# A change to a kernel

A Trainium2 kernel in raw Bass. Each change is traced through the code before it is run; then its result is given, and at the end why.

## The inputs

From the reference program:

~~~python
D_MODEL = 2048
BATCH = 1
SEQ = 256
DEPTH = 1
DEC_BATCH = 8
DEC_SEQ = 4
PAST_LEN = 2048
PAGE_SIZE = 128
MIX_WIDTH = D_MODEL
MLSTM_WIDTH = MIX_WIDTH // 2
MLSTM_HEADS = 4
MLSTM_HEAD_DIM = MLSTM_WIDTH // MLSTM_HEADS
MLSTM_CHUNK = 64
SSM_WIDTH = MIX_WIDTH - MLSTM_WIDTH
SSM_GROUP = 16
SSM_GROUPS = SSM_WIDTH // SSM_GROUP
SSM_STATE = 64
PLE_DIM = 256
PEER_HEADS = 8
PEER_KEYS = 128
PEER_EXPERTS = PEER_KEYS * PEER_KEYS
PEER_TOPK = 16
PEER_KEY_DIM = 128
PEER_BLOCK = 128
EPS = 1e-6
OFF_Q = 0
OFF_K = OFF_Q + MLSTM_WIDTH
OFF_V = OFF_K + MLSTM_WIDTH
OFF_O = OFF_V + MLSTM_WIDTH
OFF_I = OFF_O + MLSTM_WIDTH
OFF_F = OFF_I + MLSTM_HEADS
OFF_U = OFF_F + MLSTM_HEADS
IN_COLS = OFF_U + SSM_WIDTH
kernel_name = 'hymba_mlstm_s5_peer_decode_step'
~~~

The reference program's inputs, by name, type and shape:

~~~text
x_prompt: float32 [1, 256, 2048]
x_sample: float32 [8, 4, 2048]
state_mlstm_C: float32 [1, 8, 4, 256, 256]
state_mlstm_n: float32 [1, 8, 4, 256]
state_mlstm_m: float32 [1, 8, 4]
state_ssm_re: float32 [1, 8, 64, 64]
state_ssm_im: float32 [1, 8, 64, 64]
p_prompt: float32 [1, 1, 256, 256]
p_sample: float32 [1, 8, 4, 256]
norm_mix: float32 [1, 2048]
w_in: float32 [1, 2048, 5128]
b_igate: float32 [1, 4]
b_fgate: float32 [1, 4]
mlstm_norm: float32 [1, 1024]
ssm_A_re: float32 [1, 64, 64]
ssm_A_im: float32 [1, 64, 64]
ssm_B_re: float32 [1, 64, 64, 16]
ssm_B_im: float32 [1, 64, 64, 16]
ssm_C_re: float32 [1, 64, 16, 64]
ssm_C_im: float32 [1, 64, 16, 64]
ssm_D: float32 [1, 64, 16]
ssm_log_dt: float32 [1, 64]
w_glu: float32 [1, 1024, 1024]
b_glu: float32 [1, 1024]
w_out: float32 [1, 2048, 2048]
norm_ffn: float32 [1, 2048]
peer_w_q: float32 [1, 2048, 1024]
peer_keys: float32 [1, 8, 2, 128, 64]
peer_u: float32 [1, 16384, 2048]
peer_v: float32 [1, 16384, 2048]
norm_ple: float32 [1, 2048]
w_ple_gate: float32 [1, 2048, 2048]
w_ple_proj: float32 [1, 256, 2048]
norm_final: float32 [2048]
~~~

## The kernel

This version passes the check below. Parts that the changes do not touch are left out, as marked.

~~~python
from contextlib import ExitStack
import math
# ... lines 3 to 8 stand in the diff
AX = mybir.AxisListType
P = 128
D = 2048
KD = D // P
TP, NB, NS = 256, 8, 4
TS = NB * NS
T = TP + TS
TOK = [(0, 128), (128, 128), (256, TS)]
H, DH = 4, 256
MW = H * DH
G, SP_, GC = 64, 64, 16
NJ = G * SP_ // P
CH = 16
NCH = TP // CH
PH, PK, TK = 8, 128, 16
PLE = 256
EPS = 1e-6
WB = 256
# ... lines 27 to 29 left out
O_Z = 2 * NJ * T
O_U = O_Z + 32 * T
O_MIX = O_U + 8 * T
O_EX = O_MIX + 16 * T
# ... lines 34 to 42 stand in the diff
    def do(self, ins, sem=None):
        s = self.chain if sem is None else sem
        ins.then_inc(s, 1)
        self.n[s.name] = self.n.get(s.name, 0) + 1
        self.open[s.name] = s
    def settle(self):
        for name, s in self.open.items():
            n = self.n[name]
            if self.per is not None:
                i, per = self.per
                self.eng.wait_ge(s, i * per.get(name, 0) + n)
            else:
                self.eng.wait_ge(s, n)
        self.open = {}
    def loop(self, i, per):
        self.per, self.at = (i, per), dict(self.n)
    def leave(self, trips):
        per = self.per[1]
        for name, n in self.n.items():
            assert n - self.at.get(name, 0) == per.get(name, 0), (name, n - self.at.get(name, 0))
            self.n[name] = self.at.get(name, 0) + trips * per.get(name, 0)
        self.per = None
def build(nc, ins, outs):
# ... lines 66 to 79 stand in the diff
        ones = sb("ones", [P, P])
        iota = sb("iota", [P, P])
        gv = sb("gv", [P, 88])
        rstd = sb("rstd", [P, T])
        rs = sb("rs", [P, T])
        gel = sb("gel", [P, 2, T])
# ... lines 86 to 90 left out
        par = ex3[:, 0, 200:208]
# ... lines 92 to 97 stand in the diff
            if len(shape) == 2:
                ap = ap.rearrange("p (a b) -> p a b", b=shape[1])
            elif len(shape) == 3:
                ap = ap.rearrange("p (a b c) -> p a b c", b=shape[1], c=shape[2])
            return ap
# ... lines 103 to 105 left out
        zT = wk(O_Z, 32, T)
        uT = wk(O_U, 8, T)
        mix = wk(O_MIX, 16, T)
# ... lines 109 to 125 left out
        ds = bass.ds
# ... lines 127 to 135 left out
        def pe_linear(pe, name, rhs):
            base, nb, kt = STREAM[name]
            def blk(i, s, first):
                pe.wait_ge(sem(f"w_in{s}"), 16 * (base // 2 + 1) + i * 16)
                for c in range(2):
                    if not first:
                        pe.wait_ge(sem("mm_freed"), i * 4 + (2 * base + 2 * s + c - 3))
                    for k in range(kt):
                        m = pe.matmul(ps[2 * s + c][:, 0:T],
                                      ring[:, s, k * WB + c * P:k * WB + (c + 1) * P], rhs[:, k, :],
                                      start=(k == 0), stop=(k == kt - 1))
                    m.then_inc(sem("mm_done"), 1)
            i0 = 0
            if base == 0:
                blk(0, 0, True)
                blk(0, 1, True)
                i0 = 1
            with pe.Fori(i0, nb // 2) as i:
                blk(i, 0, False)
                blk(i, 1, False)
        def act_norm(act, n):
            for q in range(4):
                o_act.do(act.activation(nT[:, 4 * q:4 * q + 4, :], hT[:, 4 * q:4 * q + 4, :], ACT.Square),
# ... lines 159 to 172 stand in the diff
            o.settle()
            o.do(v.tensor_tensor(t, r, r, ALU.mult))
            o.settle()
            o.do(v.scalar_tensor_tensor(t, t, -0.5, x, ALU.mult, ALU.mult))
# ... lines 177 to 182 stand in the diff
            Ar, Ai, dre, th, mag, sn, sh, k, c, t, are, aim, fre, fim = R[:14]
# ... lines 184 to 325 left out
        CR = [wk(4096 * i, NB, 2, DH) for i in range(2)]
# ... lines 327 to 342 left out
        hb, hsq = r4[:, 0:2, :], r4[:, 2:4, :]
# ... lines 344 to 402 left out
            pe.wait_ge(sem("mm_freed"), 2 * (STREAM["glu"][0] + 4))
# ... lines 404 to 493 left out
        def act_mlstm(act, o):
# ... lines 495 to 507 left out
            for g in range(12):
                arr, rest = divmod(g, 6)
                i, half = divmod(rest, 2)
# ... lines 511 to 519 left out
            for h in range(H):
# ... lines 521 to 530 left out
                o.do(act.activation(hsq, hb, ACT.Square), sem("hsq_done"))
                act.wait_ge(sem("hms_ready"), h + 1)
# ... lines 533 to 538 stand in the diff
            v.wait_ge(sem("ml_in"), 32)
# ... lines 540 to 554 left out
            first = r4[:, :, TP:T:NS]
# ... lines 556 to 577 left out
            for i in range(3):
                for h in range(H):
                    n = TOK[i][1]
                    a = ktok[0:n, i, h * DH:(h + 1) * DH]
# ... lines 582 to 587 stand in the diff
                if h >= 2:
                    v.wait_ge(sem("num_done"), 2 * (h - 1))
                for i, (lo, hi, t0) in enumerate(((0, 256, 0), (256, 384, 128), (384, 416, TP))):
                    n = TOK[i][1]
                    o.do(v.tensor_scalar(S[0:n, lo:hi], r5[0:n, h, t0:t0 + hi - lo], cols[0:n, 4 * i + h:4 * i + h + 1],
                                         0.0, ALU.subtract, ALU.max), sem("sarg_ready") if i == 2 else None)
# ... lines 594 to 623 left out
                for b in range(NB):
                    v.wait_ge(sem("cn_done"), NB * h + b + 1)
                    cs = CR[h % 2][:, b].rearrange("p a b -> p (a b)")
# ... lines 627 to 631 left out
                o.do(v.tensor_tensor(ncol[:, 1:9, h, :], ntmp, ps[5][:, 2:18].rearrange("p (a b) -> p a b", b=2),
                                     ALU.add), sem("nc_read"))
                v.wait_ge(sem("hss_done"), h + 1)
                o.do(v.tensor_scalar(rs[:], ps[1][:, 0:T], 1.0 / DH, EPS, ALU.mult, ALU.add), sem("hms_ready"))
                v.wait_ge(sem("hsd_ready"), h + 1)
                newton(v, o, rstd[:], rs[:], r7[:, 0, :])
                for e in range(2):
                    o.do(v.scalar_tensor_tensor(hb[:, e, :], hb[:, e, :], gv[:, 64 + 2 * h + e:65 + 2 * h + e], rstd[:],
                                                ALU.mult, ALU.mult))
# ... lines 641 to 648 stand in the diff
        scr = wk(4352, 3, 16 * PK)
        tv = wk(10496, 16, TK)
        ti = work[:, 10752:11008].bitcast(U32).rearrange("p (a b) -> p a b", b=TK)
# ... lines 652 to 660 left out
# ... lines 661 to 708 stand in the diff
# ... lines 709 to 731 left out
            with pe.Fori(1, NP_) as i:
# ... lines 733 to 800 stand in the diff
                    act.wait_ge(sem("scr_done"), 4 * i + b + 1)
                    dst = scr[0:n, i, :].rearrange("p (h c k) -> p h c k", c=2, k=PK)[:, 4 * (b // 2):4 * (b // 2) + 4, b % 2, :]
                    o.do(act.copy(dst, ps[b][0:n, 0:512].rearrange("p (h k) -> p h k", k=PK)), sem("scr_copied"))
# ... lines 804 to 809 left out
            for q in range(3):
                o.do(act.copy(ex3[:, q, :], ps[4 + q][:, 0:T]), sem("ex3_copied"))
            with act.Fori(0, NP_) as i:
                o.loop(i, {"g_copied": 2})
                for s in range(2):
                    act.wait_ge(sem("g_done"), i * 2 + (s + 1))
# ... lines 816 to 851 stand in the diff
                o.settle()
                def best16(src, m, val, idx):
                    for half in range(2):
# ... lines 855 to 903 left out
            with v.Fori(1, NP_) as i:
                o.loop(i, {"oh_ready": 2, "dve_own": 14})
                for s in range(2):
                    onehots(i, s, False)
# ... lines 908 to 942 stand in the diff
# ... lines 943 to 946 left out
# ... lines 947 to 965 stand in the diff
# ... lines 966 to 968 left out
        def pe_tail(pe):
            pe.wait_ge(sem("p_in"), 48)
            pe.wait_ge(sem("pv_added"), 16)
            for i, (t0, n) in enumerate(TOK):
                for c in range(2):
                    m = pe.transpose(ps[c][:, t0:t0 + n], pN[0:n, i, c * P:(c + 1) * P], ident[0:n, 0:n])
            m.then_inc(sem("pt_done"), 1)
            pe_norm(pe, 2)
# ... lines 977 to 992 stand in the diff
                        pe.wait_ge(sem("e_copied"), c - 1)
# ... lines 994 to 996 left out
# ... lines 997 to 1005 stand in the diff
# ... lines 1006 to 1009 left out
                for j in range(4):
# ... lines 1011 to 1037 stand in the diff
                i, q = divmod(g, 4)
                n = TOK[i][1]
# ... lines 1040 to 1057 stand in the diff
                n = TOK[i][1]
# ... lines 1059 to 1062 left out
        def _(sp):
            for i, (t0, n) in enumerate(TOK):
                src = ins["x_prompt"][0, t0:t0 + n, :] if i < 2 else ins["x_sample"].rearrange("b s d -> (b s) d")
                sp.dma_start(xin[0:n, i, :], src).then_inc(sem(f"x_in{i}"), 16)
            v = sem("vec_in")
            at = 0
# ... lines 1069 to 1076 left out
            def weights(name, src, c0):
                base, nb, kt = STREAM[name]
                w = src.rearrange("(k p) n -> p k n", p=P)
                first = 0
                if base == 0:
                    for s in range(2):
                        sp.dma_start(ring[:, s, 0:kt * WB].rearrange("p (k n) -> p k n", n=WB),
                                     w[:, :, c0 + s * WB:c0 + (s + 1) * WB]).then_inc(sem(f"w_in{s}"), 16)
                    first = 1
                with sp.Fori(first, nb // 2) as i:
                    for s in range(2):
                        sp.wait_ge(sem("mm_done"), i * 4 + 2 * (base + s) - 2)
                        sp.dma_start(ring[:, s, 0:kt * WB].rearrange("p (k n) -> p k n", n=WB),
                                     w[:, :, ds(i * (2 * WB) + (c0 + s * WB), WB)]).then_inc(sem(f"w_in{s}"), 16)
            w_in = ins["w_in"][0]
            s5 = sem("s5_in")
            for q, name in enumerate(AB):
                sp.dma_start(r32[0:NJ, q, :], ins[name][0].rearrange("(j g) p -> j (g p)", g=2)).then_inc(s5, 16)
            sp.dma_start(dtr[0:NJ, :], ins["ssm_log_dt"][0].rearrange("(j g) -> j g", g=2)).then_inc(s5, 16)
            for q, name in enumerate(("re", "im")):
                sp.dma_start(Bn[q], ins[f"ssm_B_{name}"][0].rearrange("(j g) p c -> (g p) j c", g=2)).then_inc(s5, 16)
                sp.dma_start(Cn[q], ins[f"ssm_C_{name}"][0].rearrange("(u r) c p -> (r c) u p", r=8)).then_inc(s5, 16)
# ... lines 1099 to 1102 left out
            weights("u", w_in, 4 * MW + 8)
# ... lines 1104 to 1111 stand in the diff
        def _(pool):
# ... lines 1113 to 1141 left out
        def _(pe):
# ... lines 1143 to 1157 left out
            pe.wait_ge(sem("n_ready"), KD)
# ... lines 1159 to 1177 left out
            for g in range(8):
                src, q, half = [Bbd, Cbd][g // 4], (g // 2) % 2, g % 2
# ... lines 1180 to 1191 left out
            pe.wait_ge(sem("mm_freed"), 8)
# ... lines 1193 to 1220 left out
            pe_linear(pe, "glu", uT)
# ... lines 1222 to 1231 stand in the diff
        def _(act):
            o_act.eng = act
# ... lines 1234 to 1247 left out
            def copy_tiles(name, dst, fn=None):
                base, nb, kt = STREAM[name]
                def one(i, b, peeled=False):
                    act.wait_ge(sem("mm_done"), i * 4 + (2 * base + b + 1))
                    src = ps[b][:, 0:T]
                    d = dst[:, b, :] if peeled else dst[:, ds(i * 4 + b, 1), :]
                    if not peeled:
                        src = src.unsqueeze(1)
                    o.do(act.copy(d, src), sem("mm_freed"))
# ... lines 1257 to 1269 left out
            for g in range(8):
                dst = [BT, CT][g // 4][(g // 2) % 2]
                half = g % 2
# ... lines 1273 to 1285 left out
            o.do(act.copy(sout[:, 2:6, :], ps[7][:, 0:512].rearrange("p (a b) -> p a b", b=P)), sem("sout_ready"))
            o.do(act.activation(zT[:, 24:32, :], zT[:, 24:32, :], ACT.Sigmoid), sem("og_ready"))
            base = STREAM["glu"][0]
            for c in range(8):
                act.wait_ge(sem("mm_done"), 2 * base + c + 1)
                if c >= 2:
                    act.wait_ge(sem("glu_ready"), c - 1)
# ... lines 1293 to 1300 stand in the diff
        def _(v):
# ... lines 1302 to 1318 left out
            for u in range(8):
                v.wait_ge(sem("y_done"), u + 1)
                o.do(v.scalar_tensor_tensor(uT[:, u, :], uT[:, u, :], gv[:, 80 + u:81 + u], ps[4 + u % 2][:, 0:T],
                                            ALU.mult, ALU.add), sem("y_sum"))
            base = STREAM["glu"][0]
            for c in range(8):
# ... lines 1325 to 1340 stand in the diff
        "p_prompt", "p_sample", "norm_mix", "w_in", "b_igate", "b_fgate", "mlstm_norm", "ssm_A_re", "ssm_A_im",
        "ssm_B_re", "ssm_B_im", "ssm_C_re", "ssm_C_im", "ssm_D", "ssm_log_dt", "w_glu", "b_glu", "w_out", "norm_ffn",
# ... lines 1343 to 1346 left out
def kernel(**inputs):
# ... lines 1348 to 1351 left out
    arrays, ins = {}, {}
    for name in _INS:
        a = np.ascontiguousarray(inputs[name])
        arrays[f"in_{name}"] = a
        ins[name] = nc.dram_tensor(f"in_{name}", a.shape, mybir.dt.from_np(a.dtype), kind="ExternalInput").ap()
# ... lines 1357 to 1360 left out
~~~

## The check

Each version is built for the chip and then run in the instruction-level simulator with its race detector on. The run must end, and the outputs must be finite and agree with the reference within bounds. A version can fail by a data race, a semaphore race, a deadlock, NaN or inf, wrong values, a read of memory that it has not written, or a refusal by the build. The simulator fills memory that was never written with NaN and refuses most reads of bytes that still belong to an earlier tile.

## Change 1, to the kernel above

~~~diff
--- before.py
+++ after.py
@@ -3,6 +3,7 @@
 import concourse.bass as bass
 from concourse import mybir
 F32 = mybir.dt.float32
+F32R = mybir.dt.float32r
 U32 = mybir.dt.uint32
 ALU = mybir.AluOpType
 ACT = mybir.ActivationFunctionType
@@ -34,9 +35,13 @@
 WORK = P * T
 assert O_EX + 8 * T == WORK
 STREAM, _n = {}, 0
-for _name, _blocks, _kt in (("u", 4, KD), ("z", 16, KD), ("glu", 4, 8), ("out", 8, KD), ("wq", 4, KD)):
+for _name, _blocks, _kt in (("u", 4, KD), ("z", 16, KD), ("glu", 4, 8)):
     STREAM[_name] = (_n, _blocks, _kt)
     _n += _blocks
+TRIPLE, _n = {}, 0
+for _name, _tiles in (("out", KD), ("wq", 8), ("U", PK), ("gate", KD)):
+    TRIPLE[_name] = (_n, _tiles)
+    _n += _tiles
 class Own:
     def __init__(self, eng, chain):
         self.eng, self.chain, self.n, self.open, self.per = eng, chain, {}, {}, None
@@ -66,14 +71,17 @@
     ctx = ExitStack()
     with ctx:
         def sb(name, shape, dt=F32):
-            return ctx.enter_context(nc.sbuf_tensor(name, shape, dt))
+            base = nc.sbuf_base
+            t = ctx.enter_context(nc.sbuf_tensor(name, shape, dt))
+            sb_at[name] = -(-base // 32) * 32
+            return t
+        sb_at = {}
         sems = {}
         def sem(name):
             if name not in sems:
                 sems[name] = ctx.enter_context(nc.semaphore(name))
             return sems[name]
-        hT = sb("hT", [P, KD, T])
-        nT = sb("nT", [P, KD, T])
+        low = sb("low", [P, 2 * KD * T])
         ring = sb("ring", [P, 2, 4096])
         work = sb("work", [P, WORK])
         ident = sb("ident", [P, P])
@@ -92,6 +100,23 @@
         gb8 = ex3[0:8, 0, 208:209]
         rows8 = ex3[0:8, 1, :]
         ps = [ctx.enter_context(nc.psum_tensor(f"ps{i}", [P, 512], F32)) for i in range(8)]
+        low_at, ring_at, work_at = sb_at["low"], sb_at["ring"], sb_at["work"]
+        def alias(name, at, *shape, dt=F32R):
+            return nc.alloc_sbuf_tensor_at(name, [P, *shape], dt, offset=at)[:]
+        hT = low[:, 0:KD * T].rearrange("p (k t) -> p k t", t=T)
+        nT = low[:, KD * T:2 * KD * T].rearrange("p (k t) -> p k t", t=T)
+        mix_h = alias("mix_h", work_at + 4 * (O_Z + 8 * T), KD, T)
+        mix_l = alias("mix_l", work_at + 4 * O_MIX, KD, T)
+        ffn_h = alias("ffn_h", low_at + 4 * KD * T, KD, T)
+        ffn_l = alias("ffn_l", low_at, KD, T)
+        ple_h = alias("ple_h", work_at + 4 * 24000, KD, T)
+        ple_l = alias("ple_l", work_at + 4 * (24000 + KD * T), KD, T)
+        natural = [ring[:, 0, 2048 * s:2048 * s + 2048] for s in range(2)]
+        part_h = alias("part_h", ring_at + 16384, 4, 512)
+        part_l = alias("part_l", ring_at + 16384 + 8192, 4, 512)
+        act_h = alias("act_h", low_at + 4 * KD * T, 2, T)
+        act_l = alias("act_l", low_at + 4 * KD * T + 8 * T, 2, T)
+        spill = nc.dram_tensor("spill", [P, KD * T], F32).ap()
         def wk(off, *shape):
             n = math.prod(shape)
             ap = work[:, off:off + n]
@@ -159,14 +184,31 @@
                          sem("sq_done"))
             act.wait_ge(sem("ms_ready"), n + 1)
             o_act.do(act.activation(rstd[:], rs[:], ACT.Sqrt), sem("sd_ready"))
-        def dve_norm(v, o, n):
+        def dve_norm(v, o, n, high=None, lo=None):
             v.wait_ge(sem("ss_done"), n + 1)
             o.do(v.tensor_scalar(rs[:], ps[7][:, 0:T], 1.0 / D, EPS, ALU.mult, ALU.add), sem("ms_ready"))
             v.wait_ge(sem("sd_ready"), n + 1)
             newton(v, o, rstd[:], rs[:], gel[:, 0, :])
+            if high is not None and n == 1:
+                v.wait_ge(sem("h_spilled"), 16)
+            def lower(k):
+                v.wait_ge(sem("n_high"), (n - 1) * KD + k + 1)
+                o.do(v.tensor_tensor(lo[:, k, :], gel[:, k % 2, :], high[:, k, :].bitcast(F32), ALU.subtract),
+                     sem("n_ready"))
             for k in range(KD):
-                o.do(v.scalar_tensor_tensor(nT[:, k, :], hT[:, k, :], gv[:, 16 * n + k:16 * n + k + 1], rstd[:],
-                                            ALU.mult, ALU.mult), sem("n_ready"))
+                to = nT[:, k, :] if high is None else gel[:, k % 2, :]
+                if high is not None and k >= 2:
+                    v.wait_ge(sem("n_ready"), n * KD + k - 1)
+                o.do(v.scalar_tensor_tensor(to, hT[:, k, :], gv[:, 16 * n + k:16 * n + k + 1], rstd[:],
+                                            ALU.mult, ALU.mult), sem("n_ready" if high is None else "n_full"))
+                if high is not None and k:
+                    lower(k - 1)
+            if high is not None:
+                lower(KD - 1)
+        def act_norm_high(act, o, n, high):
+            for k in range(KD):
+                act.wait_ge(sem("n_full"), (n - 1) * KD + k + 1)
+                o.do(act.copy(high[:, k, :], gel[:, k % 2, :]), sem("n_high"))
         def newton(v, o, r, x, t):
             o.settle()
             o.do(v.reciprocal(r, r))
@@ -177,6 +219,80 @@
             o.settle()
             o.do(v.scalar_tensor_tensor(r, t, 1.5, r, ALU.add, ALU.mult))
             o.settle()
+        def in_pairs(eng, name, quarter, evac, per=None, o=None):
+            base, n = TRIPLE[name]
+            ev = evac or (lambda i, c, s: None)
+            lead = 1 if base == 0 else 0
+            quarter(0, 0, 0, 0 if base == 0 else 9)
+            if lead:
+                quarter(0, 1, 1, 1)
+                ev(0, 0, 0)
+                quarter(0, 2, 0, 9)
+                ev(0, 1, 1)
+            with eng.Fori(lead, n // 2 - 1) as i:
+                if o is not None:
+                    o.loop(i, per)
+                quarter(i, 1, 1, 9)
+                ev(i, 0, 0)
+                quarter(i, 2, 0, 9)
+                ev(i, 1, 1)
+                if o is not None:
+                    o.leave(n // 2 - 1 - lead)
+            e = n // 2 - 1
+            quarter(e, 1, 1, 9)
+            ev(e, 0, 0)
+            ev(e, 1, 1)
+        def tiles(sp, name, src):
+            base, n = TRIPLE[name]
+            lead = 0
+            if base == 0:
+                sp.wait_ge(sem("mm_done"), 2 * (STREAM["glu"][0] + STREAM["glu"][1]))
+                for s in range(2):
+                    sp.dma_start(natural[s].rearrange("p (k n) -> p k n", n=P), src(0, s)).then_inc(sem(f"nat_in{s}"), 16)
+                lead = 1
+            with sp.Fori(lead, n // 2) as i:
+                for s in range(2):
+                    sp.wait_ge(sem("low_done"), i * 8 + 4 * (base + s - 1))
+                    sp.dma_start(natural[s].rearrange("p (k n) -> p k n", n=P), src(i, s)).then_inc(sem(f"nat_in{s}"), 16)
+        def three(pe, bank, slot, k, rhs_h, rhs_l, start, stop):
+            j = (k % 4) * P
+            w_h, w_l = part_h[:, slot, j:j + P], part_l[:, slot, j:j + P]
+            pe.matmul(bank, w_h, rhs_h, start=start, stop=False)
+            pe.matmul(bank, w_h, rhs_l, start=False, stop=False)
+            return pe.matmul(bank, w_l, rhs_h, start=False, stop=stop)
+        def pe_quarter(pe, name, i, c, s, q, head, rhs_h, rhs_l):
+            base, _ = TRIPLE[name]
+            pe.wait_ge(sem("low_done"), i * 8 + (4 * (base + c) + q + 1))
+            if q == 0 and head > 1:
+                pe.wait_ge(sem("tile_freed"), i * 2 + (base + c - 1))
+            for k in range(4 * q, 4 * q + 4):
+                m = three(pe, ps[4 + s][:, 0:T], q, k, rhs_h[:, k, :], rhs_l[:, k, :], k == 0, k == KD - 1)
+            m.then_inc(sem("q_used"), 1)
+        def pe_triple(pe, name, rhs_h, rhs_l):
+            def quarter(i, c, s, head):
+                for q in range(4):
+                    pe_quarter(pe, name, i, c, s, q, head, rhs_h, rhs_l)
+            in_pairs(pe, name, quarter, None)
+        def high_parts(act, o, name, evac, per):
+            base, _ = TRIPLE[name]
+            def quarter(i, c, s, head):
+                act.wait_ge(sem(f"nat_in{s}"), i * 16 + 16 * ((base + c) // 2 + 1))
+                for q in range(4):
+                    if head > 0:
+                        act.wait_ge(sem("q_used"), i * 8 + (4 * (base + c) + q - 3))
+                    o.do(act.copy(part_h[:, q, :], natural[s][:, 512 * q:512 * q + 512]), sem("high_done"))
+            in_pairs(act, name, quarter, evac, {"high_done": 8, **per}, o)
+            o.open = {}
+        def low_parts(v, o, name, bank, evac, per):
+            base, _ = TRIPLE[name]
+            def quarter(i, c, s, head):
+                for q in range(4):
+                    v.wait_ge(sem("high_done"), i * 8 + (4 * (base + c) + q + 1))
+                    src = natural[s][:, 512 * q:512 * q + 512] if bank is None else bank(q)
+                    o.do(v.tensor_tensor(part_l[:, q, :], src, part_h[:, q, :].bitcast(F32), ALU.subtract),
+                         sem("low_done"))
+            in_pairs(v, name, quarter, evac, {"low_done": 8, **per}, o)
+            o.open = {}
         o_act = Own(None, sem("act_own"))
         def dve_s5_setup(v, o):
             R = [r32[0:NJ, q, :] for q in range(16)]
@@ -533,6 +649,13 @@
                 o.do(act.activation(rstd[:], rs[:], ACT.Sqrt), sem("hsd_ready"))
             act.wait_ge(sem("nrow_done"), 1)
             o.do(act.copy(nrow[0:72, :], ps[5][0:72, 0:P]), sem("nrow_copied"))
+        def split_mix(v, o, c0, n, name):
+            o.settle()
+            for c in range(c0, c0 + n):
+                o.do(v.tensor_copy(mix_h[:, c, :], mix[:, c, :]))
+            o.settle()
+            for c in range(c0, c0 + n):
+                o.do(v.tensor_tensor(mix_l[:, c, :], mix[:, c, :], mix_h[:, c, :].bitcast(F32), ALU.subtract), sem(name))
         def dve_mlstm(v, o):
             v.wait_ge(sem("mm_done"), 2 * (STREAM["z"][0] + STREAM["z"][1]))
             v.wait_ge(sem("ln_ready"), 1)
@@ -582,6 +705,7 @@
                     s = sem("col_copied") if (i, h) == (0, 0) else sem("kw_ready") if (i, h) == (2, H - 1) else None
                     o.do(v.tensor_scalar(a, a, cols[0:n, 12 + 4 * i + h:13 + 4 * i + h], DH ** -0.5, ALU.mult, ALU.mult), s)
             o.settle()
+            split_mix(v, o, 8, 8, "ys_split")
             v.wait_ge(sem("n0_copied"), 1)
             for h in range(H):
                 S, hs = S_[h % 2], h % 2
@@ -641,8 +765,8 @@
                 o.settle()
                 v.wait_ge(sem("og_ready"), 1)
                 for e in range(2):
-                    o.do(v.tensor_tensor(mix[:, 2 * h + e, :], hb[:, e, :], zT[:, 24 + 2 * h + e, :], ALU.mult),
-                         sem("hm_ready"))
+                    o.do(v.tensor_tensor(mix[:, 2 * h + e, :], hb[:, e, :], zT[:, 24 + 2 * h + e, :], ALU.mult))
+                split_mix(v, o, 2 * h, 2, "hm_ready")
         qpT = wk(0, 8, T)
         keyn = wk(2304, 16, 64)
         keyT = wk(3328, PH, PK)
@@ -661,48 +785,50 @@
         dense = wk(0, P, T)
         ohA = [ring[:, 1, 512 * s:512 * s + 512].rearrange("p (a b) -> p a b", b=P) for s in range(2)]
         ohB = [ring[:, 1, 1024 + 512 * s:1536 + 512 * s].rearrange("p (a b) -> p a b", b=P) for s in range(2)]
-        uN = [ring[:, 0, 2048 * s:2048 * s + 2048] for s in range(2)]
-        uX = [ring[:, 1, 2048 * s:2048 * s + 2048] for s in range(2)]
-        vR = [ring[:, s // 2, 2048 * (s % 2):2048 * (s % 2) + 2048] for s in range(4)]
         u_v = ins["peer_u"][0].rearrange("(a b) d -> a b d", b=PK)
         v_v = ins["peer_v"][0].rearrange("(a b) d -> a b d", b=PK)
-        WQ_END = 2 * sum(STREAM["wq"][:2])
+        WQ_END = sum(TRIPLE["wq"])
+        UB = TRIPLE["U"][0]
+        vh = alias("v_high", ring_at + 16384, 2, 1024)
+        vl = alias("v_low", ring_at + 16384 + 8192, 2, 1024)
         NP_ = 36
         def sp_peer(sp):
-            sp.wait_ge(sem("mm_done"), 2 * STREAM["wq"][0])
+            sp.wait_ge(sem("q_used"), 4 * KD)
             sp.dma_start(keyn, ins["peer_keys"][0].rearrange("h c k d -> k (h c) d")).then_inc(sem("key_in"), 16)
-            sp.wait_ge(sem("mm_done"), WQ_END)
+            sp.wait_ge(sem("low_done"), 4 * WQ_END)
             for s in range(2):
-                sp.dma_start(uN[s], u_v[:, s, :]).then_inc(sem(f"u_in{s}"), 16)
+                sp.dma_start(natural[s], u_v[:, s, :]).then_inc(sem(f"nat_in{s}"), 16)
             with sp.Fori(1, PK // 2) as i:
                 for s in range(2):
-                    sp.wait_ge(sem("ut_done"), i * 8 + (4 * s - 4))
-                    sp.dma_start(uN[s], u_v[:, ds(i * 2 + s, 1), :].rearrange("a b d -> a (b d)")).then_inc(
-                        sem(f"u_in{s}"), 16)
-            sp.wait_ge(sem("d_done"), PK)
+                    sp.wait_ge(sem("turned"), i * 8 + (4 * s - 4))
+                    sp.dma_start(natural[s], u_v[:, ds(i * 2 + s, 1), :].rearrange("a b d -> a (b d)")).then_inc(
+                        sem(f"nat_in{s}"), 16)
+            sp.wait_ge(sem("turned"), 4 * PK)
             for half in range(2):
                 cs = slice(half * 1024, half * 1024 + 1024)
                 first = 0
                 if half == 0:
-                    for s in range(4):
-                        sp.dma_start(vR[s].rearrange("p (a b) -> p a b", a=2), v_v[:, 2 * s:2 * s + 2, cs]).then_inc(
+                    for s in range(2):
+                        sp.dma_start(natural[s].rearrange("p (a b) -> p a b", a=2), v_v[:, 2 * s:2 * s + 2, cs]).then_inc(
                             sem(f"v_in{s}"), 16)
+                    sp.wait_ge(sem("q_used"), 4 * (UB + PK))
+                    sp.dma_start(low[:, 0:KD * T], spill).then_inc(sem("h_back"), 16)
                     first = 1
-                with sp.Fori(first, 16) as i:
-                    for s in range(4):
-                        sp.wait_ge(sem("v_done"), i * 4 + (64 * half + s - 3))
-                        sp.dma_start(vR[s].rearrange("p (a b) -> p a b", a=2), v_v[:, ds(i * 8 + 2 * s, 2), cs]).then_inc(
+                with sp.Fori(first, 32) as i:
+                    for s in range(2):
+                        sp.wait_ge(sem("vl_done"), i * 4 + (128 * half + 2 * s - 2))
+                        sp.dma_start(natural[s].rearrange("p (a b) -> p a b", a=2), v_v[:, ds(i * 4 + 2 * s, 2), cs]).then_inc(
                             sem(f"v_in{s}"), 16)
         def pe_peer(pe):
             pe.wait_ge(sem("key_in"), 16)
             for g in range(2):
                 for j in range(4):
                     h = 4 * g + j
-                    m = pe.transpose(ps[4 + g][:, j * P:(j + 1) * P], keyn[:, 2 * h:2 * h + 2, :].rearrange("p a b -> p (a b)"),
+                    m = pe.transpose(ps[g][:, j * P:(j + 1) * P], keyn[:, 2 * h:2 * h + 2, :].rearrange("p a b -> p (a b)"),
                                      ident[:])
                 m.then_inc(sem("key_done"), 1)
             pe.wait_ge(sem("key_copied"), 2)
-            pe.wait_ge(sem("mm_freed"), WQ_END)
+            pe.wait_ge(sem("tile_freed"), WQ_END)
             for i, (t0, n) in enumerate(TOK):
                 for g in range(2):
                     if i:
@@ -733,68 +859,56 @@
                 for s in range(2):
                     spread(i, s, False)
             pe.wait_ge(sem("g_copied"), 2 * NP_)
-            def turn(n2, s, off, first):
-                pe.wait_ge(sem(f"u_in{s}"), n2 * 16 + 16)
+            def turn(i, c, s, q, first=False):
+                if q == 0:
+                    pe.wait_ge(sem(f"nat_in{s}"), i * 16 + 16 * ((UB + c) // 2 + 1))
+                if not first:
+                    pe.wait_ge(sem("low_done"), i * 8 + (4 * (UB + c) + q - 3))
+                for j in range(4):
+                    k = 4 * q + j
+                    m = pe.transpose(ps[q][:, j * P:(j + 1) * P], natural[s][:, k * P:(k + 1) * P], ident[:])
+                m.then_inc(sem("turned"), 1)
+            def dots(i, c, s, last=False):
                 for q in range(4):
-                    if not first:
-                        pe.wait_ge(sem(f"ut_copied{q % 2}"), n2 * 4 + (2 * s - 2 + q // 2 + 1))
-                    for j in range(4):
-                        k = 4 * q + j
-                        m = pe.transpose(ps[q][:, j * P:(j + 1) * P], uN[s][:, k * P:(k + 1) * P], ident[:])
-                    m.then_inc(sem("ut_done"), 1)
-            def dots(n2, s, first):
-                for q in range(2):
-                    pe.wait_ge(sem(f"ut_copied{q}"), n2 * 4 + (2 * s + 2))
-                if not first:
-                    pe.wait_ge(sem("gelu_done"), n2 * 2 + (s - 1))
-                for k in range(KD):
-                    m = pe.matmul(ps[4 + s][:, 0:T], uX[s][:, k * P:(k + 1) * P], nT[:, k, :],
-                                  start=(k == 0), stop=(k == KD - 1))
-                m.then_inc(sem("d_done"), 1)
-            turn(0, 0, 0, True)
-            turn(0, 1, 0, False)
-            dots(0, 0, True)
-            turn(1, 0, 0, False)
-            dots(0, 1, True)
-            with pe.Fori(1, PK // 2 - 1) as i:
-                turn(i, 1, 0, False)
-                dots(i, 0, False)
-                turn(i + 1, 0, 0, False)
-                dots(i, 1, False)
-            e = PK // 2 - 1
-            turn(e, 1, 0, False)
-            dots(e, 0, False)
-            dots(e, 1, False)
-            pe.wait_ge(sem("act_ready"), PK)
-            pe.wait_ge(sem("gelu_done"), PK)
+                    if q < 2:
+                        turn(i, c, s, q + 2)
+                    elif not last:
+                        turn(i, c + 1, 1 - s, q - 2)
+                    pe_quarter(pe, "U", i, c, s, q, 9, ffn_h, ffn_l)
+            turn(0, 0, 0, 0, True)
+            turn(0, 0, 0, 1, True)
+            with pe.Fori(0, PK // 2 - 1) as i:
+                dots(i, 0, 0)
+                dots(i, 1, 1)
+            dots(PK // 2 - 1, 0, 0)
+            dots(PK // 2 - 1, 1, 1, True)
+            pe.wait_ge(sem("tile_freed"), UB + PK)
             for half in range(2):
                 if half:
                     pe.wait_ge(sem("pv_added"), 8)
-                def four(i, kind):
-                    for s in range(4):
-                        pe.wait_ge(sem(f"v_in{s}"), i * 16 + (256 * half + 16))
-                        for b in range(2):
-                            for c in range(8):
-                                m = pe.matmul(ps[c][:, 0:T], vR[s][:, b * 1024 + c * P:b * 1024 + (c + 1) * P],
-                                              work[:, ds(i * (8 * T) + (2 * s + b) * T, T)],
-                                              start=(kind == 0 and s == 0 and b == 0),
-                                              stop=(kind == 2 and s == 3 and b == 1))
+                def pair(i, kind):
+                    for s in range(2):
+                        pe.wait_ge(sem("vl_done"), i * 2 + (128 * half + s + 1))
+                        pe.wait_ge(sem("al_done"), i * 2 + (128 * half + s + 1))
+                        st_, sp_ = kind == 0 and s == 0, kind == 2 and s == 1
+                        for c in range(8):
+                            w_h, w_l = vh[:, s, c * P:(c + 1) * P], vl[:, s, c * P:(c + 1) * P]
+                            pe.matmul(ps[c][:, 0:T], w_h, act_h[:, s, :], start=st_, stop=False)
+                            pe.matmul(ps[c][:, 0:T], w_h, act_l[:, s, :], start=False, stop=False)
+                            m = pe.matmul(ps[c][:, 0:T], w_l, act_h[:, s, :], start=False, stop=sp_)
                         m.then_inc(sem("v_done"), 1)
-                four(0, 0)
-                with pe.Fori(1, 15) as i:
-                    four(i, 1)
-                four(15, 2)
+                pair(0, 0)
+                with pe.Fori(1, PK // 2 - 1) as i:
+                    pair(i, 1)
+                pair(PK // 2 - 1, 2)
         def act_peer(act, o):
-            base, nb, _k = STREAM["wq"]
-            with act.Fori(0, nb // 2) as i:
-                o.loop(i, {"mm_freed": 4})
-                for b in range(4):
-                    act.wait_ge(sem("mm_done"), i * 4 + (2 * base + b + 1))
-                    o.do(act.copy(qpT[:, ds(i * 4 + b, 1), :], ps[b][:, 0:T].unsqueeze(1)), sem("mm_freed"))
-                o.leave(nb // 2)
+            def copy_q(i, c, s):
+                act.wait_ge(sem("q_used"), i * 8 + 4 * (TRIPLE["wq"][0] + c + 1))
+                o.do(act.copy(work[:, ds(i * (2 * T) + c * T, T)], ps[4 + s][:, 0:T]), sem("tile_freed"))
+            high_parts(act, o, "wq", copy_q, {"tile_freed": 2})
             for g in range(2):
                 act.wait_ge(sem("key_done"), g + 1)
-                o.do(act.copy(keyT[:, 4 * g:4 * g + 4, :], ps[4 + g][:, 0:512].rearrange("p (a b) -> p a b", b=P)),
+                o.do(act.copy(keyT[:, 4 * g:4 * g + 4, :], ps[g][:, 0:512].rearrange("p (a b) -> p a b", b=P)),
                      sem("key_copied"))
             for i, (t0, n) in enumerate(TOK):
                 for b in range(4):
@@ -816,36 +930,39 @@
                     o.do(act.copy(dense[:, :, ds(i * 8 + 4 * s, 4)], ps[s][:, 0:512].rearrange("p (t k) -> p k t", k=P)),
                          sem("g_copied"))
                 o.leave(NP_)
-            def turned(i, s, first):
-                if not first:
-                    act.wait_ge(sem("d_done"), i * 2 + (s - 1))
-                for q in (0, 2):
-                    act.wait_ge(sem("ut_done"), i * 8 + (4 * s + q + 1))
-                    o.do(act.copy(uX[s][:, 512 * q:512 * q + 512], ps[q][:, 0:512]), sem("ut_copied0"))
-            def gelu(i, s, first):
-                act.wait_ge(sem("d_done"), i * 2 + (s + 1))
-                if not first:
-                    act.wait_ge(sem("act_ready"), i * 2 + (s - 1))
+            def high(i, c, s, head):
+                for q in range(4):
+                    act.wait_ge(sem("turned"), i * 8 + (4 * c + q + 1))
+                    act.wait_ge(sem("q_used"), i * 8 + (4 * (UB + c) + q - 3))
+                    o.do(act.copy(part_h[:, q, :], ps[q][:, 0:512]), sem("high_done"))
+            def gelu(i, c, s):
+                act.wait_ge(sem("q_used"), i * 8 + 4 * (UB + c + 1))
+                act.wait_ge(sem("tile_freed"), i * 2 + (UB + c - 1))
                 o.do(act.activation(gel[:, s, :], ps[4 + s][:, 0:T], ACT.Gelu_apprx_tanh), sem("gelu_done"))
-            turned(0, 0, True)
-            turned(0, 1, True)
-            gelu(0, 0, True)
-            turned(1, 0, False)
-            gelu(0, 1, True)
-            with act.Fori(1, PK // 2 - 1) as i:
-                o.loop(i, {"ut_copied0": 4, "gelu_done": 2})
-                turned(i, 1, False)
-                gelu(i, 0, False)
-                turned(i + 1, 0, False)
-                gelu(i, 1, False)
-                o.leave(PK // 2 - 2)
-            e = PK // 2 - 1
-            turned(e, 1, False)
-            gelu(e, 0, False)
-            gelu(e, 1, False)
+            in_pairs(act, "U", high, gelu, {"high_done": 8, "gelu_done": 2}, o)
             o.open = {}
+            act.wait_ge(sem("q_used"), 4 * (UB + PK))
+            act.wait_ge(sem("tile_freed"), UB + PK)
+            for half in range(2):
+                def four(i, head):
+                    for s in range(4):
+                        if s % 2 == 0:
+                            act.wait_ge(sem(f"v_in{s // 2}"), i * 16 + (16 * 32 * half + 16))
+                        if not (head and s < 2):
+                            act.wait_ge(sem("v_done"), i * 4 + (128 * half + s - 1))
+                        o.do(act.copy(vh[:, s % 2, :], natural[s // 2][:, 1024 * (s % 2):1024 * (s % 2) + 1024]),
+                             sem("vh_done"))
+                        o.do(act.copy(act_h[:, s % 2, :], work[:, ds(i * (4 * T) + s * T, T)]), sem("ah_done"))
+                if half == 0:
+                    four(0, True)
+                with act.Fori(1 - half, 32) as i:
+                    o.loop(i, {"vh_done": 4, "ah_done": 4})
+                    four(i, False)
+                    o.leave(31 + half)
+                o.open = {}
         def dve_peer(v, o):
             hr = "p (h r) -> p h r"
+            low_parts(v, o, "wq", None, None, {})
             for i, (t0, n) in enumerate(TOK):
                 v.wait_ge(sem("scr_copied"), 4 * i + 4)
                 s3 = scr[0:n, i, :].rearrange("p (a k) -> p a k", k=PK)
@@ -908,35 +1025,28 @@
                 o.leave(NP_ - 1)
             o.open = {}
             v.wait_ge(sem("g_copied"), 2 * NP_)
-            def turned(i, s, first):
-                if not first:
-                    v.wait_ge(sem("d_done"), i * 2 + (s - 1))
-                for q in (1, 3):
-                    v.wait_ge(sem("ut_done"), i * 8 + (4 * s + q + 1))
-                    o.do(v.tensor_copy(uX[s][:, 512 * q:512 * q + 512], ps[q][:, 0:512]), sem("ut_copied1"))
-            def gate(i, s):
-                v.wait_ge(sem("gelu_done"), i * 2 + (s + 1))
-                a = work[:, ds(i * (2 * T) + s * T, T)]
-                o.do(v.tensor_tensor(a, a, gel[:, s, :], ALU.mult), sem("act_ready"))
-            turned(0, 0, True)
-            turned(0, 1, True)
-            gate(0, 0)
-            turned(1, 0, False)
-            gate(0, 1)
-            with v.Fori(1, PK // 2 - 1) as i:
-                o.loop(i, {"ut_copied1": 4, "act_ready": 2})
-                turned(i, 1, False)
-                gate(i, 0)
-                turned(i + 1, 0, False)
-                gate(i, 1)
-                o.leave(PK // 2 - 2)
-            e = PK // 2 - 1
-            turned(e, 1, False)
-            gate(e, 0)
-            gate(e, 1)
-            o.open = {}
+            def gate(i, c, s):
+                v.wait_ge(sem("gelu_done"), i * 2 + (c + 1))
+                a = work[:, ds(i * (2 * T) + c * T, T)]
+                o.do(v.tensor_tensor(a, a, gel[:, s, :], ALU.mult), sem("tile_freed"))
+            low_parts(v, o, "U", lambda q: ps[q][:, 0:512], gate, {"tile_freed": 2})
             for half in range(2):
-                v.wait_ge(sem("v_done"), 64 * (half + 1))
+                def four(i):
+                    for s in range(4):
+                        v.wait_ge(sem("vh_done"), i * 4 + (128 * half + s + 1))
+                        o.do(v.tensor_tensor(vl[:, s % 2, :], natural[s // 2][:, 1024 * (s % 2):1024 * (s % 2) + 1024],
+                                             vh[:, s % 2, :].bitcast(F32), ALU.subtract), sem("vl_done"))
+                        v.wait_ge(sem("ah_done"), i * 4 + (128 * half + s + 1))
+                        o.do(v.tensor_tensor(act_l[:, s % 2, :], work[:, ds(i * (4 * T) + s * T, T)],
+                                             act_h[:, s % 2, :].bitcast(F32), ALU.subtract), sem("al_done"))
+                with v.Fori(0, 32) as i:
+                    o.loop(i, {"vl_done": 4, "al_done": 4})
+                    four(i)
+                    o.leave(32)
+                o.open = {}
+                v.wait_ge(sem("v_done"), 128 * (half + 1))
+                if half == 0:
+                    v.wait_ge(sem("h_back"), 16)
                 for c in range(8):
                     h = hT[:, 8 * half + c, :]
                     o.do(v.tensor_tensor(h, h, ps[c][:, 0:T], ALU.add), sem("pv_added"))
@@ -947,19 +1057,19 @@
         yout = wk(8192, 3, D)
         def sp_tail(sp):
             w = ins["w_ple_gate"][0].rearrange("(k p) n -> p k n", p=P)
-            sp.wait_ge(sem("v_done"), 128)
+            sp.wait_ge(sem("v_done"), 256)
             for i, (t0, n) in enumerate(TOK):
                 src = ins["p_prompt"][0, 0, t0:t0 + n, :] if i < 2 else ins["p_sample"][0].rearrange("b s d -> (b s) d")
                 sp.dma_start(pN[0:n, i, :], src).then_inc(sem("p_in"), 16)
             for s in range(2):
-                sp.dma_start(ring[:, s, :].rearrange("p (k n) -> p k n", n=WB), w[:, :, s * WB:(s + 1) * WB]).then_inc(
-                    sem(f"pw_in{s}"), 16)
+                sp.dma_start(natural[s].rearrange("p (k n) -> p k n", n=P), w[:, :, s * P:(s + 1) * P]).then_inc(
+                    sem(f"nat_in{s}"), 16)
             sp.dma_start(proj, ins["w_ple_proj"][0].rearrange("(k p) n -> p k n", p=P)).then_inc(sem("proj_in"), 16)
-            with sp.Fori(1, 4) as i:
+            with sp.Fori(1, KD // 2) as i:
                 for s in range(2):
-                    sp.wait_ge(sem("gate_mm"), i * 4 + (2 * s - 2))
-                    sp.dma_start(ring[:, s, :].rearrange("p (k n) -> p k n", n=WB),
-                                 w[:, :, ds(i * (2 * WB) + s * WB, WB)]).then_inc(sem(f"pw_in{s}"), 16)
+                    sp.wait_ge(sem("low_done"), i * 8 + 4 * (TRIPLE["gate"][0] + s - 1))
+                    sp.dma_start(natural[s].rearrange("p (k n) -> p k n", n=P), w[:, :, ds(i * 256 + s * P, P)]).then_inc(
+                        sem(f"nat_in{s}"), 16)
             for i, (t0, n) in enumerate(TOK):
                 dst = outs[0][0, t0:t0 + n, :] if i < 2 else outs[1].rearrange("b s d -> (b s) d")
                 for q in range(2):
@@ -977,16 +1087,6 @@
             pe.wait_ge(sem("pt_copied"), 1)
             pe.wait_ge(sem("n_ready"), 3 * KD)
             pe.wait_ge(sem("proj_in"), 16)
-            def pair(i, first):
-                for s in range(2):
-                    pe.wait_ge(sem(f"pw_in{s}"), i * 16 + 16)
-                    for c in range(2):
-                        if not first:
-                            pe.wait_ge(sem("sig_done"), i * 4 + (2 * s + c - 3))
-                        for k in range(KD):
-                            m = pe.matmul(ps[2 * s + c][:, 0:T], ring[:, s, k * WB + c * P:k * WB + (c + 1) * P],
-                                          nT[:, k, :], start=(k == 0), stop=(k == KD - 1))
-                        m.then_inc(sem("gate_mm"), 1)
             def embed(c8):
                 for c in range(2 * c8, 2 * c8 + 2):
                     if c >= 2:
@@ -997,9 +1097,8 @@
                     m.then_inc(sem("e_done"), 1)
             for c8 in range(8):
                 embed(c8)
-            pair(0, True)
-            with pe.Fori(1, 4) as i:
-                pair(i, False)
+            pe.wait_ge(sem("e_copied"), KD)
+            pe_triple(pe, "gate", ple_h, ple_l)
             pe_norm(pe, 3)
             pe.wait_ge(sem("n_ready"), 4 * KD)
             for g in range(12):
@@ -1011,27 +1110,23 @@
                     m = pe.transpose(ps[g % 4][0:n, j * P:(j + 1) * P], nT[:, 4 * q + j, t0:t0 + n], ident[:])
                 m.then_inc(sem("yt_done"), 1)
         eT = wk(14336, KD, T)
+        sg = wk(19000, 2, T)
         def act_tail(act, o):
             act.wait_ge(sem("pt_done"), 1)
             for c in range(2):
                 o.do(act.copy(pT[:, c, :], ps[c][:, 0:T]), sem("pt_copied") if c else None)
             act.wait_ge(sem("pv_added"), 16)
             act_norm(act, 2)
+            act_norm_high(act, o, 2, ple_h)
             for c in range(KD):
                 act.wait_ge(sem("e_done"), c + 1)
                 o.do(act.copy(eT[:, c, :], ps[4 + c % 2][:, 0:T]), sem("e_copied"))
-            def sig(i, first):
-                for b in range(4):
-                    act.wait_ge(sem("gate_mm"), i * 4 + (b + 1))
-                    if not (first and b < 2):
-                        act.wait_ge(sem("gate_used"), i * 4 + (b - 1))
-                    o.do(act.activation(gel[:, b % 2, :], ps[b][:, 0:T], ACT.Sigmoid), sem("sig_done"))
+            def sig(i, c, s):
+                b = TRIPLE["gate"][0]
+                act.wait_ge(sem("q_used"), i * 8 + 4 * (b + c + 1))
+                o.do(act.activation(sg[:, s, :], ps[4 + s][:, 0:T], ACT.Sigmoid), sem("sig_done"))
             o.open = {}
-            sig(0, True)
-            with act.Fori(1, 4) as i:
-                o.loop(i, {"sig_done": 4})
-                sig(i, False)
-                o.leave(3)
+            high_parts(act, o, "gate", sig, {"sig_done": 2})
             act.wait_ge(sem("h_added"), KD)
             act_norm(act, 3)
             for g in range(0, 12, 2):
@@ -1040,18 +1135,18 @@
                 act.wait_ge(sem("yt_done"), g + 1)
                 o.do(act.copy(yout[0:n, i, 512 * q:512 * q + 512], ps[g % 4][0:n, 0:512]), sem("y_out0"))
         def dve_tail(v, o):
-            dve_norm(v, o, 2)
+            dve_norm(v, o, 2, ple_h, ple_l)
             v.wait_ge(sem("e_copied"), KD)
-            with v.Fori(0, 4) as i:
-                o.loop(i, {"gate_used": 4, "h_added": 4})
-                for b in range(4):
-                    v.wait_ge(sem("sig_done"), i * 4 + (b + 1))
-                    e = eT[:, ds(i * 4 + b, 1), :]
-                    h = hT[:, ds(i * 4 + b, 1), :]
-                    o.do(v.tensor_tensor(e, e, gel[:, b % 2:b % 2 + 1, :], ALU.mult), sem("gate_used"))
-                    o.settle()
-                    o.do(v.tensor_tensor(h, h, e, ALU.add), sem("h_added"))
-                o.leave(4)
+            def gated(i, c, s):
+                v.wait_ge(sem("sig_done"), i * 2 + (c + 1))
+                e = work[:, ds(i * (2 * T) + (14336 + c * T), T)]
+                h = low[:, ds(i * (2 * T) + c * T, T)]
+                o.do(v.tensor_tensor(e, e, sg[:, s, :], ALU.mult), sem("tile_freed"))
+                v.wait_ge(sem("tile_freed"), i * 2 + (TRIPLE["gate"][0] + c + 1))
+                o.do(v.tensor_tensor(h, h, e, ALU.add), sem("h_added"))
+            low_parts(v, o, "gate", None, gated, {"tile_freed": 2, "h_added": 2})
+            o.open = {}
+            v.wait_ge(sem("h_added"), KD)
             dve_norm(v, o, 3)
             for g in range(1, 12, 2):
                 i, q = divmod(g, 4)
@@ -1104,8 +1199,10 @@
             weights("z", w_in, 0)
             weights("glu", ins["w_glu"][0], 0)
             sp_mlstm(sp)
-            weights("out", ins["w_out"][0], 0)
-            weights("wq", ins["peer_w_q"][0], 0)
+            tiles(sp, "out", lambda i, c: ins["w_out"][0].rearrange("(k p) n -> p k n", p=P)[:, :, ds(i * 256 + c * P, P)])
+            sp.wait_ge(sem("tile_freed"), KD)
+            sp.dma_start(spill, low[:, 0:KD * T]).then_inc(sem("h_spilled"), 16)
+            tiles(sp, "wq", lambda i, c: ins["peer_w_q"][0].rearrange("(k p) n -> p k n", p=P)[:, :, ds(i * 256 + c * P, P)])
             sp_peer(sp)
             sp_tail(sp)
         @block.gpsimd
@@ -1222,10 +1319,11 @@
             pe_mlstm(pe)
             pe.wait_ge(sem("glu_ready"), 8)
             pe.wait_ge(sem("hm_ready"), 2 * H)
-            pe_linear(pe, "out", mix)
+            pe.wait_ge(sem("ys_split"), 8)
+            pe_triple(pe, "out", mix_h, mix_l)
             pe_norm(pe, 1)
             pe.wait_ge(sem("n_ready"), 2 * KD)
-            pe_linear(pe, "wq", nT)
+            pe_triple(pe, "wq", ffn_h, ffn_l)
             pe_peer(pe)
             pe_tail(pe)
         @block.scalar
@@ -1293,8 +1391,10 @@
                 o.do(act.activation(gel[:, c % 2, :], ps[c % 4][:, 0:T], ACT.Sigmoid, bias=gv[:, 72 + c:73 + c]),
                      sem("mm_freed"))
             act_mlstm(act, o)
-            act.wait_ge(sem("mm_freed"), 2 * (STREAM["out"][0] + STREAM["out"][1]))
+            high_parts(act, o, "out", None, {})
+            act.wait_ge(sem("tile_freed"), KD)
             act_norm(act, 1)
+            act_norm_high(act, o, 1, ffn_h)
             act_peer(act, o)
             act_tail(act, o)
         @block.vector
@@ -1325,16 +1425,13 @@
                 v.wait_ge(sem("mm_freed"), 2 * base + c + 1)
                 o.do(v.tensor_tensor(mix[:, 8 + c, :], uT[:, c, :], gel[:, c % 2, :], ALU.mult), sem("glu_ready"))
             dve_mlstm(v, o)
-            base, nb, _k = STREAM["out"]
-            with v.Fori(0, nb // 2) as i:
-                o.loop(i, {"mm_freed": 4})
-                for b in range(4):
-                    v.wait_ge(sem("mm_done"), i * 4 + (2 * base + b + 1))
-                    h = hT[:, ds(i * 4 + b, 1), :]
-                    o.do(v.tensor_tensor(h, h, ps[b][:, 0:T].unsqueeze(1), ALU.add), sem("mm_freed"))
-                o.leave(nb // 2)
-            o.settle()
-            dve_norm(v, o, 1)
+            def add(i, c, s):
+                v.wait_ge(sem("q_used"), i * 8 + (4 * c + 4))
+                h = low[:, ds(i * (2 * T) + c * T, T)]
+                o.do(v.tensor_tensor(h, h, ps[4 + s][:, 0:T], ALU.add), sem("tile_freed"))
+            low_parts(v, o, "out", None, add, {"tile_freed": 2})
+            o.settle()
+            dve_norm(v, o, 1, ffn_h, ffn_l)
             dve_peer(v, o)
             dve_tail(v, o)
 _INS = ["x_prompt", "x_sample", "state_mlstm_C", "state_mlstm_n", "state_mlstm_m", "state_ssm_re", "state_ssm_im",
~~~

### Trace

1. The diff, in order.
- `F32R`; `STREAM` loses out and wq. `TRIPLE`: out (0,16), wq (16,8), U (24,128), gate (152,16).
- `low` replaces `hT` and `nT`. F32R aliases are placed over work, low and ring. DRAM `spill` is new.
- `dve_norm` and `act_norm_high`: n_full, n_high, n_ready, gel.
- `in_pairs`, `tiles`, `three`, `pe_quarter`, `high_parts`, `low_parts`: nat_in, high_done, low_done, q_used, tile_freed, banks 4 and 5.
- `split_mix`: mix_h, mix_l, ys_split, hm_ready.
- Peer: keys to banks 0/1, U loop, V loop with vh, vl, act_h, act_l, h_back.
- Tail: gate through `pe_triple`, `sg`, ple_h, ple_l.

2. Space and aliases. T=288, KD*T=4608 floats. `low` holds 36864 B, equal to the old hT plus nT, so nothing grows. O_Z=18432, O_U=27648, O_MIX=29952, O_EX=34560. mix_h covers 20736..25344, which is zT[8:24]; mix_l covers mix itself. ple_h covers 24000..28608 and ple_l 28608..33216, inside 36864. eT ends at 18944 and sg covers 19000..19576. part_h and part_l fill ring slot 1, natural fills slot 0. All byte offsets are multiples of 32 (82944, 96000, 114432, 18432, 2304). No live pair overlaps here.

3. Does `split_mix` overwrite live zT? z has q, k, v, o at 8 tiles each. The ys call writes mix_h[8:16] = zT[16:24], the v tiles; the call for head h writes zT[8+2h:10+2h], that head's k, after hb is finished, so its scores have been used. The wait that puts the v transposes before the ys call would be in left-out lines 556 to 577; that cannot be judged. mix_l is an in-place subtract after a settle, and mix is not read again. hm_ready still totals 8, ys_split 8.

4. Legality. Every `three` operand is F32R, written through an F32R alias by `act.copy`, `tensor_copy` or `tensor_tensor`. Each matmul has N=288, inside one bank. The U low part reads one PSUM input and one SBUF input. DMA and PSUM never meet.

5. "out" counts. PE tile 0 waits low_done 1..4, tile 1 5..8; tile 2 also waits tile_freed 1. ACT tile 1 quarter q waits q_used 1+q, so part_h[q] is free. SP at i=1, s=0 waits low_done 4, s=1 waits 8. The last trip e=7 handles tiles 14 and 15. Can PE enter banks 4/5 early, since heads 0 and 1 skip tile_freed? Its low_done wait follows DVE's and ACT's whole mlstm streams, including `act.copy(nrow..., ps[5]...)`; both queues are strict FIFO, as the Trainium skill on PSUM says. No cycle: DVE performs add(t-2) before low(t), and PE tile t needs only that.

6. Norm 1 and the spill. SP waits tile_freed 16, then spills; DVE waits h_spilled 16 before any ffn_l write. `lower(k-1)` overwrites hT[k-1], already read by the n_full instruction k-1. ffn_h lands over the squares, which PE finished before ss_done. Is gel[k%2] still unread by ACT when rewritten? `v.wait_ge(sem("n_ready"), n * KD + k - 1)` means lower(k-2) finished, which itself waited n_high. `dve_norm` needs a settled hT: the cleared `o.open` makes `o.settle()` empty, but ss_done follows ACT's tile_freed 16.

7. wq. SP i=0, s=0 waits low_done 60, so tile 14 is done; s=1 waits 64. nat_in: (16)//2+1=9 loads. PE tile 0 wants tile_freed 15; ACT increments reach 24. Increments by DVE (out) and ACT (wq) are ordered, since ACT waited for 16 first. Key transposes moved to banks 0/1, whose readers precede low_done; scores wait key_copied 2 and tile_freed 24. The onehots over part_h come after scr_copied, so after wq.

8. U. turn(t,q) waits low_done 4(24+t)+q-3, exactly tile t-1 quarter q. For t=0, q=2 that is 95 against 96 present. DVE reads a bank only after high_done, so ACT and DVE do not read one bank together. Could PE's quarter(t,0), needing tile_freed for t-2, block turned(t,3) that ACT's high(t) needs? ACT runs gelu(t-2) before high(t), and DVE gate(t-2) before low(t), so it proceeds. Middle trip i=30: turn c=2 waits nat_in0 480+224=704, the 44 loads made by tile 60+2. Last: dots(63,1) turns nothing of a next tile. Trips 63 match `o.leave`. gelu's tile_freed wait 23+t protects gel.

9. V. The natural DMA waits turned 512; h_back waits q_used 608, after all ffn_l reads. Tile t's vh and act_h wait v_done t-1, so slot t-2 was consumed; half 1 starts at 127. SP waits vl_done 2 and 4 at i=1, and 126, 128 at half 1. v_in target 16*32*half+16 fits 32 loads per slot. Head tiles overwrite part_h and ffn_h after q_used 608. PE waits vl_done and al_done; start appears only on the first matmul of each bank, stop on the last. DVE waits v_done 128 and h_back before adding; half 1 waits pv_added 8. Own counts: 4+31*4, then 32*4.

10. Tail. nat_in continues at 76 loads; 152//2+1=77 is right. SP i=1 waits low_done 612 = 4*153. PE tile 0 wants tile_freed 151 of 152. sg carries no direct reuse wait: sig(t) waits q_used for tile t, whose first quarter waited tile_freed 152+t-1, hence gated(t-2) had read sg. `gated` waits its own tile_freed before reading e. ACT's first high writes over vh follow nat_in, issued after v_done 256. n_ready ends at 64, h_added at 16.

11. Settles. tile_freed is shared between engines, which would make an Own count wrong, but every `high_parts` and `low_parts` ends with `o.open = {}` and no settle occurs inside them. The values come out right: w_h·x_h + w_h·x_l + w_l·x_h drops only the low-low product.

12. Weighing. No printed line yields a fault. The riskiest new access is mix_h over the v and k tiles; the k part is closed by its place after each head's product, the v part leans on left-out waits. The sg reuse is closed by `pe.wait_ge(sem("tile_freed"), ...)`. The forecast is a pass, with a race the main alternative.

Verdict before the run: it passes the check (chance of passing: 75 in 100).

### Result

The version passed the check.

## Why change 1 passed

A near version failed with a data race:

~~~text
RaceCondition: Single-core race (core 0)
READ(work) without proper synchronization with prior op WRITE(work) which is DVE instruction #3198, but this READ is only synchronized with DVE instructions through #3197.
Prior Instruction I-6617 : DVE TensorTensor out=[dt.float32@work_set:R[DVE_tmp_6624][[36864, 128], [1, 288]]] in=[dt.float32@work_set:R[DVE_tmp_6624][[36864, 128], [1, 288]], dt.float32@work_set+19000:[[36864, 128], [1, 288]]] op=AluOpType.mult  update:S[tile_freed]++1
[cut]
~~~

From that version to this one:

~~~diff
--- before.py
+++ after.py
@@ -1143,5 +1143,5 @@
                 h = low[:, ds(i * (2 * T) + c * T, T)]
                 o.do(v.tensor_tensor(e, e, sg[:, s, :], ALU.mult), sem("tile_freed"))
-                o.settle()
+                v.wait_ge(sem("tile_freed"), i * 2 + (TRIPLE["gate"][0] + c + 1))
                 o.do(v.tensor_tensor(h, h, e, ALU.add), sem("h_added"))
             low_parts(v, o, "gate", None, gated, {"tile_freed": 2, "h_added": 2})
~~~

The place most easily broken is `gated`: the DVE multiplies `e` in place, then adds `e` to `h`. The Trainium skill on VectorE says the DRAIN does not make a same-engine read-after-write safe, so the second instruction needs a wait.

The near version used `o.settle()`. `Own` counts only its own increments of `tile_freed`: for the DVE 16 from "out" and 128 from "U", 144 in all. ACT's `copy_q` adds 8 more for "wq". After the first gate multiply, `settle` therefore waits for 145, while the semaphore already stands at 152; the multiply raises it to 153. Each later trip is short by the same 8, so the wait is met before the multiply ends.

The message fits: the prior write is a `mult` that reads `work_set+19000`, which is `sg`, and updates `tile_freed`. The reader, not named, is likely the add.

The passing line, `v.wait_ge(sem("tile_freed"), i * 2 + (TRIPLE["gate"][0] + c + 1))`, counts from base 152: 153 for tile 0, 154 for tile 1. Only gate multiplies raise the semaphore past 152. That the short count is the cause follows from the code; the message shows the missing order.

On a chip. No chip run of this version is shown, and a pass in the simulator leaves that open.

The trace in hindsight. The forecast was right. Steps 10 and 11 decided it: step 10 notes that "`gated` waits its own tile_freed before reading e", and step 11 that sharing `tile_freed` would make an `Own` count wrong but that no settle stands inside the pair loops. Neither computed the 144 against 152, and step 12 ranked the `mix_h` alias as riskiest instead of this wait. Step 3 rested on left-out lines for the v tiles under `mix_h`; the pass settles that doubt for the simulator only.

To carry over. When a semaphore is incremented by more than one engine across phases, check that each same-engine wait counts every engine's increments and not only those its own helper recorded.
